# Two-layer modulated transformer block with windowed attention, matrix-memory mixing and FFNs

A Trainium2 kernel in raw Bass, and a series of changes to it. Each change is traced through the code, then its result is given.

Each engine runs its own instruction stream, and counting semaphores order the streams; the two layers are one `Fori` loop over `DEPTH`. Sync loads weight strips into two `w_raw` slots, the scalar engine rounds them to `w_hi`, GpSimd forms the remainder `w_lo`, and the tensor engine runs three passes per strip into PSUM. The vector engine takes each branch's output from PSUM, gates it and adds it to the resident `x`, while the scalar engine squares the new tiles for the next norm. Modulation vectors come in jobs: the first is done by tensor-engine matmuls on `ada_w`, the later ones by the vector engine in `ada_acc` during the FFN parts. Most work buffers are views of one `pool`, so regions are reused and semaphore counts keep their users on different engines apart.

## The kernel

This version passes the check below. Parts that the changes do not touch are left out, as marked.

~~~python
from contextlib import ExitStack
import concourse.bass as bass
from concourse import mybir
F32 = mybir.dt.float32
F32R = mybir.dt.float32r
ACT = mybir.ActivationFunctionType
ALU = mybir.AluOpType
AX_X = mybir.AxisListType.X
P = 128
D_MODEL = 1024
KT = D_MODEL // P
DEPTH = 2
GRID_W = 64
NLAT = 512
NCTX = 128
NTOK = NLAT + NCTX
ROWS = NLAT // GRID_W
H_A, HD_A = 8, 64
H_B, HD_B = 4, 128
D_FF = 2816
N_MOD = 9
EPS = 1e-6
# ... lines 23 to 25 left out
CH = NTOK // P
LCH = NLAT // P
FF_PARTS = (8, 8, 6)
assert sum(FF_PARTS) * P == D_FF
VW = HD_B + 1
ROWP = 36
FROW = 64
QB_KEY = (0, 64, 192, 256)
QB_KIND = (0, 1, 1, 2)
WIN = 256
NUNIT = H_A * CH
C_ID, C_BO, C_ON, C_ROT, C_MASK, C_RESET = 0, 128, 256, 384, 512, 768
C_EPS = C_RESET + NTOK
C_ONE = C_EPS + 1
N_CONST = C_ONE + 1
P_GQK, P_GHN, P_BG, P_M0 = 0, 2, 6, 7
N_PAR = 8
ROW_STEPS, ROW_ABS, ROW_M = 18, 1, 8
NUM_FWD, NUM_BWD = 9, 10
NUM_STEPS = H_B * (NUM_FWD + NUM_BWD)
JOBS = N_MOD // 3
JOB_W = 3 * D_MODEL
JOB_PARTS = JOB_W // 1024
JOB_T = JOB_W // P
FFN_PAIRS = D_FF // P + 3 * KT // 2
INA_PAIRS, INB_PAIRS, OB_PAIRS, Y_PAIRS, O_PAIRS = 6, 6, 2, 2 * KT, KT // 2
MIX_PAIRS = INA_PAIRS + INB_PAIRS + OB_PAIRS + Y_PAIRS + O_PAIRS
PAIRS = 2 * FFN_PAIRS + MIX_PAIRS
SPLITS = (PAIRS + 1, PAIRS)
BUF = PAIRS // 2
X_UPD = 2 * 3 * KT + KT
X_IN = 16
H_TILES = 4 * KT
def build(nc, io):
    with ExitStack() as ctx:
        def sb(name, shape, dt=F32):
            return ctx.enter_context(nc.sbuf_tensor(name, shape, dt))
        def sem(name):
            return ctx.enter_context(nc.semaphore(name))
# ... lines 65 to 82 left out
        eps = const[:, C_EPS:C_EPS + 1]
        def area(at, *shape):
            n = 1
            for s in shape:
                n *= s
            a = pool[:, at:at + n]
            if len(shape) == 2:
                return a.rearrange("p (a b) -> p a b", b=shape[1])
            if len(shape) == 3:
                return a.rearrange("p (a b c) -> p a b c", b=shape[1], c=shape[2])
            return a
        hx, sq, rstd = area(0, 2, NTOK), area(2 * NTOK, 2, NTOK), area(4 * NTOK, NTOK)
        sg, gt, ssum = area(5 * NTOK, 2, NTOK), area(7 * NTOK, 2, NTOK), area(9 * NTOK, NTOK)
        ada_acc, ada_w = area(6400, 2, JOB_W), area(6400 + 2 * JOB_W, JOB_PARTS, 1024)
        qkv = area(0, 12, NTOK)
        att = area(8 * NTOK, CH, H_A * HD_A)
        v_tok = area(7680, 8, 512)
        cache_v, cache_k = area(11776, 512), area(12288, 4, P)
        bias = area(12800, 6, 384)
        s_neg, p_att, p_t = area(15104, 2, 384), area(15872, 2, 384), area(16640, 2, 384)
        qsq, qrs = area(15104, 2, NTOK), area(16384, 1024)
# ... lines 104 to 128 left out
        bank = [ctx.enter_context(nc.psum_tensor(f"pair{b}", [P, 3, 512], F32)) for b in range(2)]
        m1 = ctx.enter_context(nc.psum_tensor("m1", [P, 512], F32))
        m2 = ctx.enter_context(nc.psum_tensor("m2", [P, 512], F32))
        pa, pb = bank
        def piece1(b):
            return bank[b][:, 0:2, 0:T1]
        def piece2(b):
            return bank[b][:, 2, :].rearrange("p (a b) -> p a b", b=T2)
        def by_column(ap):
            return ap.rearrange("p (c r) -> p r c", r=ROWS)
        def by_row(ap):
            return ap.rearrange("p (r c) -> p r c", c=GRID_W)
# ... lines 141 to 144 left out
        raw_free = [sem("raw_free0"), sem("raw_free1")]
        hi_ready = [sem("hi_ready0"), sem("hi_ready1")]
        lo_ready = [sem("lo_ready0"), sem("lo_ready1")]
        strip_done = [sem("strip_done0"), sem("strip_done1")]
        taken = [sem("taken0"), sem("taken1")]
        cond_ready = sem("cond_ready")
        ada_in = [sem(f"ada_in{j}") for j in range(JOB_PARTS)]
        ada_step = sem("ada_step")
        acc_zeroed, ada_summed, mods = sem("acc_zeroed"), sem("ada_summed"), sem("mods")
        sq_ready, ssum_step, ms_done = sem("sq_ready"), sem("ssum_step"), sem("ms_done")
        ln_done, rstd_ready = sem("ln_done"), sem("rstd_ready")
        h_scaled, h_hi_ready, h_lo_ready = (sem(s) for s in ("h_scaled", "h_hi_ready", "h_lo_ready"))
        cache_in = sem("cache_in")
        silu_done, g_hi_ready, g_lo_ready = (sem(s) for s in ("silu_done", "g_hi_ready", "g_lo_ready"))
# ... lines 159 to 181 left out
        INA = FFN_PAIRS
        INB = INA + INA_PAIRS
        OB = INB + INB_PAIRS
        YS = OB + OB_PAIRS
        OS = YS + Y_PAIRS
        F2 = OS + O_PAIRS
        def fills(l, pair):
            return l * BUF + pair // 2 + 1
        def filled(l, pair):
            return l * PAIRS + pair + 2
        def ada_steps(l, j):
            return l * (JOBS * KT) + (j + 1) * KT
        def row_of(n):
            return 32 * (n % 2) + n // 2
        def steps_before(l, n):
            return l * NUM_STEPS + (n // 2) * (NUM_FWD + NUM_BWD) + (n % 2) * NUM_FWD
        def at_views(dst, c):
            src = pa[:, c % 2, :]
            if c == LCH:
                return src.rearrange("p (f t) -> p f t", f=4), dst[:, 0:4, NLAT:NTOK]
            w = GRID_W // LCH
            return (src.rearrange("p (f c r) -> p f c r", f=4, r=ROWS),
                    dst[:, 0:4, 0:NLAT].rearrange("p f (r c) -> p f c r", r=ROWS)[:, :, c * w:(c + 1) * w, :])
        settled = sem("settled")
        def settle(eng):
            eng.sem_inc(settled, 1)
        block = ctx.enter_context(nc.Block())
        @block.sync
        def _(sp):
            for s in range(2):
                sp.sem_inc(raw_free[s], 1)
            def load(s, l, use, src):
                sp.wait_ge(raw_free[s], l * SPLITS[s] + use + 1)
                sp.dma_start(w_raw[:, s, 0:src.shape[-1]], src).then_inc(landed[s], 16)
            def stream(l, pairs, use, src):
                with sp.Fori(0, pairs) as i:
                    for s in range(2):
                        load(s, l, use[s] + i, src[l, bass.ds(i * 2 + s, 1), :, :].rearrange("a p n -> p (a n)"))
            def ada(n, at):
                for j in range(JOB_PARTS):
                    sp.wait_ge(ada_step, n * JOB_PARTS + (j + 1))
                    sp.dma_start(ada_w[:, j:j + 1, :], io["w_ada"][bass.ds(at, 1), :, j * 1024:(j + 1) * 1024]
                                 .rearrange("a p n -> p a n")).then_inc(ada_in[j], 16)
            def ffn(l, use, up, dn, dn_last, jobs):
                for f, n in enumerate(FF_PARTS):
                    first = sum(FF_PARTS[:f])
                    part, before = up[:, 2 * first:2 * (first + n)], [u + first + 4 * f for u in use]
                    if f < len(jobs):
                        with sp.Fori(0, KT) as i:
                            for s in range(2):
                                load(s, l, before[s] + i, part[l, bass.ds(i * 2 + s, 1), :, :]
                                     .rearrange("a p n -> p (a n)"))
                            ada(i + ada_steps(l, jobs[f]), i + (l * (JOBS * KT) + jobs[f] * KT))
                    else:
                        stream(l, n, before, part)
                    src = dn[:, f * KT:(f + 1) * KT] if f < 2 else dn_last
                    stream(l, KT // 2, [u + first + n + 4 * f for u in use], src)
            with sp.Fori(0, KT) as i:
                ada(i, i + (DEPTH * JOBS - 1) * KT)
            with sp.Fori(0, DEPTH) as l:
                ffn(l, (0, 0), io["up1"], io["dn1a"], io["dn1b"], (0, 1))
                stream(l, INA_PAIRS, (INA, INA), io["w_in"][:, 0:12])
                load(0, l, INB, io["wg"][bass.ds(l, 1)].rearrange("a p n -> p (a n)"))
                for s in range(2):
                    load(s, l, INB + 1 - s, io["w_in"][bass.ds(l, 1), 12 + s].rearrange("a p n -> p (a n)"))
                sp.wait_ge(h_lo_ready, l * H_TILES + KT + 1)
                sp.wait_ge(mods, l * (3 * JOBS) + 9)
                for h in range(H_A):
                    if h >= 2:
                        sp.wait_ge(s_taken, l * NUNIT + (h - 1) * CH)
                    sp.dma_start(bias[:, 3 * (h % 2):3 * (h % 2) + 3, :],
                                 io["bias"][bass.ds(l, 1), h].rearrange("a p k n -> p (a k) n")
# ... lines 254 to 262 left out
                             io["w_in"][l, bass.ds(d * 2 + 28 + s, 1), :, :].rearrange("a p n -> p (a n)"))
                    for s in range(2):
                        load(s, l, d * 2 + (YS + 2 - s),
                             io["w_pab"][l, bass.ds(d * 2 + s, 1), :, :].rearrange("a p n -> p (a n)"))
                stream(l, O_PAIRS, (OS + 1, OS), io["w_o"])
                sp.wait_ge(ht_lo, (l + 1) * CH)
                settle(sp)
                ffn(l, (F2 + 1, F2), io["up2"], io["dn2a"], io["dn2b"], (2,))
            sp.wait_ge(x_upd, X_IN + DEPTH * X_UPD)
            sp.dma_start(io["y"], x[:]).then_inc(out_done, 16)
            sp.wait_ge(out_done, 16)
            sp.wait_ge(kv_out, DEPTH * 32)
            sp.wait_ge(cout_out, DEPTH * 8 * 16)
            sp.wait_ge(m_out, DEPTH * 32)
        @block.gpsimd
        def _(po):
            def split_lo(s, l, n):
                po.wait_ge(hi_ready[s], l * SPLITS[s] + n + 1)
                nc.gpsimd.tensor_tensor(w_lo[:, s, :], w_raw[:, s, :], w_hi[:, s, :].bitcast(F32),
                                        ALU.subtract).then_inc(lo_ready[s], 1)
                po.wait_ge(lo_ready[s], l * SPLITS[s] + n + 1)
                po.sem_inc(raw_free[s], 1)
            with po.Fori(0, DEPTH) as l:
                with po.Fori(0, INB) as i:
                    for s in range(2):
                        split_lo(s, l, i)
                split_lo(0, l, INB)
                po.wait_ge(qk_normed, (l + 1) * 8)
                settle(po)
                po.dma_start(io["new_k"][bass.ds(l, 1)].rearrange("a p f t -> p (a f) t"),
                             qkv[:, 4:8, NLAT:NTOK]).then_inc(kv_out, 16)
                po.wait_ge(taken[1], fills(l, INB - 1) + 1)
                settle(po)
                po.dma_start(io["new_v"][bass.ds(l, 1)].rearrange("a p f t -> p (a f) t"),
                             qkv[:, 8:12, NLAT:NTOK]).then_inc(kv_out, 16)
                for s in range(2):
                    split_lo(s, l, INB + 1 - s)
                po.wait_ge(at_done, (l + 1) * CH)
                settle(po)
                po.dma_start(pool[:, 10260:10260 + NTOK + NLAT], io["rope"]).then_inc(rope_in, 16)
                with po.Fori(1, INB_PAIRS) as i:
                    for s in range(2):
                        split_lo(s, l, i + INB + 1 - s)
                for s in range(2):
                    split_lo(s, l, OB + 1 - s)
                po.wait_ge(row_step, l * ROW_STEPS + ROW_M)
                settle(po)
                po.dma_start(io["new_m"][bass.ds(l, 1), 0].rearrange("a h o -> (a h) o"),
                             row_m[0:H_B, NTOK - 1:NTOK]).then_inc(m_out, 16)
                po.dma_start(io["new_m"][bass.ds(l, 1), 1].rearrange("a h o -> (a h) o"),
                             row_m[32:32 + H_B, NLAT:NLAT + 1]).then_inc(m_out, 16)
                for n in range(2 * H_B):
                    if n < 2:
                        po.wait_ge(cols_done, (l + 1) * 2)
                        po.wait_ge(row_step, (l + 1) * ROW_STEPS)
                    else:
                        po.wait_ge(inter_done, l * 8 + n - 1)
                    settle(po)
                    po.dma_start(c_seq[n % 2][:, 0:1, :], io["state_c"][bass.ds(l, 1), :, n, :]
                                 .rearrange("a p n -> p a n")).then_inc(c_in[n % 2], 16)
                    if n >= 1:
                        po.wait_ge(cout_ready, l * 8 + n)
                        settle(po)
                        po.dma_start(io["new_c"][bass.ds(l, 1), :, n - 1, :].rearrange("a p n -> p a n"),
                                     c_out[:, (n - 1) % 2:(n - 1) % 2 + 1, :]).then_inc(cout_out, 16)
                po.wait_ge(cout_ready, l * 8 + 8)
                settle(po)
                po.dma_start(io["new_c"][bass.ds(l, 1), :, 7, :].rearrange("a p n -> p a n"),
                             c_out[:, 1:2, :]).then_inc(cout_out, 16)
                with po.Fori(1, PAIRS - OB) as i:
                    for s in range(2):
                        split_lo(s, l, i + OB + 1 - s)
        @block.scalar
        def _(ac):
            ac.dma_start(const[:], io["const"]).then_inc(const_in, 16)
            ac.dma_start(cond[:], io["cond"]).then_inc(const_in, 16)
            ac.dma_start(job_par[:], io["job_par"]).then_inc(const_in, 16)
            ac.dma_start(x[:], io["x"]).then_inc(x_upd, X_IN)
            for s in range(2):
                ac.sem_inc(strip_done[s], 1)
                ac.sem_inc(taken[s], 1)
            ac.wait_ge(const_in, 48)
            nc.scalar.activation(cond[:], cond[:], ACT.Silu).then_inc(cond_ready, 1)
            def split_hi(s, l, n):
                ac.wait_ge(strip_done[s], l * SPLITS[s] + n + 1)
                ac.wait_ge(landed[s], (l * SPLITS[s] + n) * 16 + 16)
                nc.scalar.activation(w_hi[:, s, :], w_raw[:, s, :], ACT.Copy).then_inc(hi_ready[s], 1)
            def squares(n, done, pair):
                for k in (2 * pair, 2 * pair + 1):
                    if done is not None:
                        ac.wait_ge(x_upd, done + (k + 1))
                    if k >= 3:
                        ac.wait_ge(ssum_step, n * (KT - 1) + (k - 2))
                    nc.scalar.activation(sq[:, k % 2, :] if k else ssum, x[:, k, :], ACT.Square).then_inc(sq_ready, 1)
            def norm(l, i):
                n = l * 3 + i
                ac.wait_ge(ms_done, n + 1)
                nc.scalar.activation(rstd[:, 0:T1], m1[:, 0:T1], ACT.Ln, bias=eps).then_inc(ln_done, 1)
                nc.scalar.activation(rstd[:, T1:NTOK], m2[:, 0:T2], ACT.Ln, bias=eps).then_inc(ln_done, 1)
                ac.wait_ge(ln_done, n * 2 + 2)
                nc.scalar.activation(rstd, rstd, ACT.Exp, scale=-0.5).then_inc(rstd_ready, 1)
                for k in range(KT):
                    ac.wait_ge(h_scaled, n * KT + (k + 1))
                    for g, cols in ((0, slice(0, NLAT)), (1, slice(NLAT, NTOK))):
                        ins = nc.scalar.activation(h_hi[:, k, cols], hx[:, k % 2, cols], ACT.Identity,
                                                   bias=mod[:, 3 * i * KT + k, g:g + 1])
                    ins.then_inc(h_hi_ready, 1)
            def last_pairs(l, at, n, done, next_splits=True):
                for i in range(KT // 2):
                    if i < KT // 2 - 1 or next_splits:
                        for s in range(2):
                            split_hi(s, l, at[s] + i)
                    squares(n, done, i)
            def ffn(l, base, split, j, last):
                for f, n in enumerate(FF_PARTS):
                    first = sum(FF_PARTS[:f])
                    at = base + first + 4 * f
                    with ac.Fori(0, n // 2) as q:
                        for b in range(2):
                            for s in range(2):
                                split_hi(s, l, q * 2 + (at + b + 1 + (split if s == 0 else 0)))
                            ac.wait_ge(strip_done[1], q * 2 + filled(l, at + b))
                            nc.scalar.activation(sg[:, b, 0:T1], bank[b][:, 0, 0:T1], ACT.Silu)
                            nc.scalar.activation(sg[:, b, T1:NTOK], bank[b][:, 2, 0:T2], ACT.Silu)\
                                .then_inc(silu_done, 1)
                            ac.wait_ge(taken[b], q + (fills(l, at + b) + 1))
                            nc.scalar.activation(g_hi[:, bass.ds(q * 2 + b, 1), :],
                                                 gt[:, b:b + 1, :], ACT.Copy).then_inc(g_hi_ready, 1)
                    at += n
                    if f < 2:
                        with ac.Fori(0, KT // 2) as i:
                            for s in range(2):
                                split_hi(s, l, i + (at + 1 + (split if s == 0 else 0)))
                    else:
                        last_pairs(l, (at + 1 + split, at + 1), l * 3 + 1 + 2 * j,
                                   l * X_UPD + X_IN + (2, 6)[j] * KT, not last)
            def q_rs(l, t):
                nc.scalar.activation(qrs[:, 0:NLAT], m1[:], ACT.Ln, bias=eps).then_inc(qln_done, 1)
                nc.scalar.activation(qrs[:, NLAT:NTOK], m2[:, 0:NCTX], ACT.Ln, bias=eps).then_inc(qln_done, 1)
                ac.wait_ge(qln_done, (l * 8 + t) * 2 + 2)
                nc.scalar.activation(qrs[:, 0:NTOK], qrs[:, 0:NTOK], ACT.Exp, scale=-0.5).then_inc(qrs_ready, 1)
            ac.wait_ge(x_upd, X_IN)
            for p in range(KT // 2):
                squares(0, None, p)
            with ac.Fori(0, DEPTH) as l:
                ac.wait_ge(x_upd, l * X_UPD + X_IN)
                ac.dma_start(par[:], io["par"][bass.ds(l, 1)].rearrange("a p n -> p (a n)")).then_inc(par_in, 16)
                for s in range(2):
                    split_hi(s, l, 0)
                norm(l, 0)
                ffn(l, F1, 0, 0, False)
                norm(l, 1)
                ac.wait_ge(mods, l * (3 * JOBS) + 9)
                ac.dma_start(cache_v, io["cache_v"][bass.ds(l, 1)].rearrange("a p n -> p (a n)")).then_inc(cache_in, 16)
                ac.dma_start(cache_k, io["cache_k"][bass.ds(l, 1)].rearrange("a p f n -> p (a f) n")).then_inc(cache_in, 16)
# ... lines 418 to 472 left out
                ac.wait_ge(cols_done, l * 2 + 2)
                nc.scalar.activation(col[:, 0, :], m1[:, 0:180], ACT.Copy).then_inc(cols_ready, 1)
                nc.scalar.activation(col[:, 1, :], m1[:, 180:360], ACT.Exp).then_inc(cols_ready, 1)
                nc.scalar.activation(small[:, 8:48], m1[:, 360:400], ACT.Exp).then_inc(cols_ready, 1)
                nc.scalar.activation(col[:, 2, :], m2[:, 0:180], ACT.Exp).then_inc(cols_ready, 1)
                nc.scalar.activation(col[:, 3, :], m2[:, 180:360], ACT.Exp, scale=-1.0).then_inc(cols_ready, 1)
                ac.wait_ge(cols_ready, l * 5 + 5)
                for n in range(2 * H_B):
# ... lines 481 to 515 left out
                    nc.scalar.activation(h_hi[:, k, :], y[:, k, :], ACT.Copy).then_inc(h_hi_ready, 1)
                last_pairs(l, (OS + 2, OS + 1), l * 3 + 2, l * X_UPD + X_IN + 3 * KT)
                norm(l, 2)
                ffn(l, F2, 1, 1, True)
        @block.tensor
        def _(pe):
            def passes(s, k, t, out1, out2, xh, xl, begin, end, shared=False):
                w = slice(k * P, (k + 1) * P)
                for j, (a, b) in enumerate(((w_hi, xh), (w_hi, xl), (w_lo, xh))):
                    first, last = begin and j == 0, end and j == 2
                    nc.tensor.matmul(out1, a[:, s, w], b[:, t, 0:T1], start=first, stop=last)
                    mm = nc.tensor.matmul(out2, a[:, s, w], b[:, t, T1:NTOK], start=first and not (shared and s == 1),
                                          stop=last and not (shared and s == 0))
                return mm
            def strip(s, l, n, out1, out2, xh, xl, tiles):
                pe.wait_ge(lo_ready[s], l * SPLITS[s] + n + 1)
                for k, t in enumerate(tiles):
                    mm = passes(s, k, t, out1, out2, xh, xl, k == 0, k == len(tiles) - 1)
                mm.then_inc(strip_done[s], 1)
            def pair(l, at, pos, xh, xl, tiles, ready=None, extra=0, q=0, tiles1=None):
# ... lines 536 to 542 left out
                    return
                for s in range(2):
                    pe.wait_ge(lo_ready[s], l * SPLITS[s] + before[s] + 1)
                for k in tiles:
                    pe.wait_ge(h_lo_ready, ready + (k + 1))
                    for s in range(2):
                        mm = passes(s, k, k, *out[s], xh, xl, k == 0, k == len(tiles) - 1, True)
                        if k == len(tiles) - 1:
                            mm.then_inc(strip_done[s], 1)
            def pairs(l, at, count, xh, xl, tiles, ready=None, extra=0):
                settle(pe)
                if ready is not None:
                    for b in range(2):
                        pair(l, at + b, b, xh, xl, tiles, None if b else ready, extra)
                with pe.Fori(0 if ready is None else 1, count // 2) as q:
                    for b in range(2):
                        pair(l, at + b, b, xh, xl, tiles, None, extra, q)
            def norm(l, i):
                n = l * 3 + i
                pe.wait_ge(ssum_step, n * (KT - 1) + (KT - 1))
                nc.tensor.matmul(m1[:, 0:T1], mean_ones, ssum[:, 0:T1], start=True, stop=True)
                nc.tensor.matmul(m2[:, 0:T2], mean_ones, ssum[:, T1:NTOK], start=True, stop=True).then_inc(ms_done, 1)
            def modulation(job):
                pe.wait_ge(ada_step, job * (KT * JOB_PARTS) + (KT * JOB_PARTS + JOB_PARTS))
                settle(pe)
                for t in range(JOB_T):
                    for g in range(2):
                        mm = nc.tensor.matmul(m1[:, 2 * t + g:2 * t + g + 1], ada_acc[:, g, t * P:(t + 1) * P], one,
                                              start=True, stop=True)
                mm.then_inc(ada_summed, 1)
            def ffn(l, base, extra, j, jobs):
                for f, n in enumerate(FF_PARTS):
                    at = base + sum(FF_PARTS[:f]) + 4 * f
                    pairs(l, at, n, h_hi, h_lo, range(KT), None if f else l * H_TILES + (0, 3 * KT)[j], extra)
                    pe.wait_ge(g_lo_ready, (l * 2 + j) * (D_FF // P) + sum(FF_PARTS[:f + 1]) + 2)
                    pairs(l, at + n, KT // 2, g_hi, g_lo, range(n), None, extra)
                    if f < len(jobs):
                        if f:
                            pe.wait_ge(mods, l * (3 * JOBS) + 3 * jobs[f] + 3)
                        modulation(l * JOBS + (jobs[f] + 1))
            pe.wait_ge(const_in, 48)
            pe.wait_ge(cond_ready, 1)
            for k in range(KT):
                for j in range(JOB_PARTS):
                    pe.wait_ge(ada_in[j], k * 16 + 16)
                    for t in range(JOB_T // JOB_PARTS):
                        at, edge = j * (JOB_T // JOB_PARTS) + t, (k, j, t)
                        mm = nc.tensor.matmul(m1[:, 2 * at:2 * at + 2], ada_w[:, j, t * P:(t + 1) * P], cond[:, k, :],
                                              start=edge == (0, 0, 0), stop=edge == (KT - 1, JOB_PARTS - 1, JOB_T // JOB_PARTS - 1))
                    mm.then_inc(ada_step, 1)
            pe.sem_inc(ada_summed, 1)
            with pe.Fori(0, DEPTH) as l:
                pe.wait_ge(mods, l * (3 * JOBS) + 3)
                norm(l, 0)
                ffn(l, F1, 0, 0, (0, 1))
                pe.wait_ge(mods, l * (3 * JOBS) + 9)
                norm(l, 1)
                pairs(l, INA, INA_PAIRS, h_hi, h_lo, range(KT), l * H_TILES + KT)
# ... lines 601 to 622 left out
                def scores(u):
# ... lines 624 to 632 left out
                    k = cache_k[hp, h // 2, :] if qb < LCH else qkv[hp, 4 + h // 2, NLAT:NTOK]
                    nc.tensor.matmul(out[:, WIN:384], q, k, start=True, stop=True).then_inc(s_done, 1)
                def parts(u):
                    return range(3) if u % CH < LCH else range(2, 3)
                def turn(u):
                    n = l * NUNIT + u
                    pe.wait_ge(p_ready, n + 1)
                    if u == 0:
                        pe.wait_ge(vt_taken, l * 8 + 8)
                    if u >= 2:
                        pe.wait_ge(pt_taken, n - 1)
                    out = (pa[:, 2, :], pb[:, 0, :])[u % 2]
                    for j in parts(u):
                        mm = nc.tensor.transpose(out[:, j * P:(j + 1) * P], p_att[:, u % 2, j * P:(j + 1) * P], ident)
                    mm.then_inc(pt_done, 1)
# ... lines 648 to 772 left out
                norm(l, 2)
                ffn(l, F2, 1, 1, (2,))
        @block.vector
        def _(dv):
            dv.sem_inc(g_lo_ready, 2)
            dv.sem_inc(ty_step, 1)
            dv.sem_inc(ada_step, JOB_PARTS)
            dv.wait_ge(const_in, 48)
            def norm(l, i):
                n, m = (l * 3 + i) * KT, l * H_TILES + (0, KT, 3 * KT)[i]
                both = ((0, slice(0, NLAT)), (1, slice(NLAT, NTOK)))
                dv.wait_ge(rstd_ready, l * 3 + i + 1)
                def low(k):
                    dv.wait_ge(h_hi_ready, m + k + 1)
                    for g, cols in both:
                        ins = nc.vector.scalar_tensor_tensor(h_lo[:, k, cols], hx[:, k % 2, cols],
                                                             mod[:, 3 * i * KT + k, g:g + 1],
                                                             h_hi[:, k, cols].bitcast(F32), ALU.add, ALU.subtract)
                    ins.then_inc(h_lo_ready, 1)
                for k in range(KT):
                    if k >= 2:
                        dv.wait_ge(h_lo_ready, m + k - 1)
                    for g, cols in both:
                        ins = nc.vector.scalar_tensor_tensor(hx[:, k % 2, cols], x[:, k, cols], mod_a[:, i, k, g:g + 1],
                                                             rstd[:, cols], ALU.mult, ALU.mult)
                    ins.then_inc(h_scaled, 1)
                    if k >= 1:
                        low(k - 1)
                low(KT - 1)
            def sum_squares(n, pair):
                for k in (2 * pair, 2 * pair + 1):
                    if k == 0:
                        continue
                    dv.wait_ge(sq_ready, n * KT + (k + 1))
                    if k >= 2:
                        dv.wait_ge(ssum_step, n * (KT - 1) + (k - 1))
                    nc.vector.tensor_tensor(ssum, ssum, sq[:, k % 2, :], ALU.add).then_inc(ssum_step, 1)
            def zero_acc(job):
                nc.vector.memset(ada_acc, 0.0).then_inc(acc_zeroed, 1)
                dv.wait_ge(acc_zeroed, job)
            def ada(n, k):
                for j in range(JOB_PARTS):
                    dv.wait_ge(ada_in[j], n * 16 + 16)
                    dv.wait_ge(ada_step, n * JOB_PARTS + (j + 1))
                    for g in range(2):
                        cols = slice(j * 1024, (j + 1) * 1024)
                        ins = nc.vector.scalar_tensor_tensor(ada_acc[:, g:g + 1, cols], ada_w[:, j:j + 1, :],
                                                             cond[:, bass.ds(k, 1), g:g + 1].rearrange("p a b -> p (a b)"),
                                                             ada_acc[:, g:g + 1, cols], ALU.mult, ALU.add)
                    ins.then_inc(ada_step, 1)
            def modulation(job, i, at):
                dv.wait_ge(ada_summed, job + 1)
                nc.vector.tensor_tensor(mod[:, i * JOB_T:(i + 1) * JOB_T, :],
                                        m1[:, 0:2 * JOB_T].rearrange("p (j g) -> p j g", g=2),
                                        job_par[:, bass.ds(at, JOB_T), None].broadcast_to([P, JOB_T, 2]),
                                        ALU.add).then_inc(mods, 1)
                dv.wait_ge(mods, job * 3 + 1)
                nc.vector.scalar_tensor_tensor(
                    mod_a[:, i], mod[:, (3 * i + 1) * KT:(3 * i + 2) * KT, :], 1.0,
                    job_par[:, bass.ds(at + JOB_T, KT), None].broadcast_to([P, KT, 2]), ALU.add, ALU.mult).then_inc(mods, 1)
                nc.vector.tensor_scalar(gate[:, i], mod[:, (3 * i + 2) * KT:(3 * i + 3) * KT, :],
                                        1.0 if i == 1 else 0.5, None, ALU.mult).then_inc(mods, 1)
                dv.wait_ge(mods, job * 3 + 3)
            def add_to_x(l, at, done, which, q=0):
                b = at % 2
                dv.wait_ge(strip_done[1], q * 2 + filled(l, at))
                dv.wait_ge(x_upd, done)
                for s in range(2):
                    t = done_tile(q, b, s)
                    end = s * T2 + NLAT - T1
                    for g, cols, ps in ((0, slice(0, T1), bank[b][:, s:s + 1, 0:T1]),
                                        (0, slice(T1, NLAT), bank[b][:, 2:3, s * T2:end]),
                                        (1, slice(NLAT, NTOK), bank[b][:, 2:3, end:(s + 1) * T2])):
                        ins = nc.vector.scalar_tensor_tensor(x[:, t, cols], ps, gate_at(which, t, g), x[:, t, cols],
                                                             ALU.mult, ALU.add)
                    ins.then_inc(x_upd, 1)
                dv.wait_ge(x_upd, done + 2)
                dv.sem_inc(taken[b], 1)
            def done_tile(q, b, s):
                return bass.ds(q * 4 + (2 * b + s), 1)
            def gate_at(which, t, g):
                return gate[:, which, t, g]
            def add_pairs(l, at, done, which, n=None):
                if n is not None:
                    for p in range(KT // 2):
                        if p >= 1:
                            sum_squares(n, p - 1)
                        add_to_x(l, at + p % 2, done + 2 * p, which, p // 2)
                    sum_squares(n, KT // 2 - 1)
                    return
                settle(dv)
                with dv.Fori(0, KT // 4) as q:
                    for b in range(2):
                        add_to_x(l, at + b, q * 4 + (done + 2 * b), which, q)
            def ffn(l, base, j, jobs):
                step = JOB_T + KT
                for f, n in enumerate(FF_PARTS):
                    first = sum(FF_PARTS[:f])
                    at = base + first + 4 * f
                    if f < len(jobs):
                        zero_acc(l * JOBS + (jobs[f] + 1))
                    settle(dv)
                    with dv.Fori(0, n // 2) as q:
                        for b in range(2):
                            if f < len(jobs):
                                ada(q * 2 + (b + ada_steps(l, jobs[f])), q * 2 + b)
                            done = q * 2 + (l * 2 + j) * (D_FF // P) + (first + b)
                            dv.wait_ge(silu_done, done + 1)
                            dv.wait_ge(g_lo_ready, done + 1)
                            nc.vector.tensor_tensor(gt[:, b, 0:T1], sg[:, b, 0:T1], bank[b][:, 1, 0:T1], ALU.mult)
                            nc.vector.tensor_tensor(gt[:, b, T1:NTOK], sg[:, b, T1:NTOK], bank[b][:, 2, T2:2 * T2],
                                                    ALU.mult).then_inc(taken[b], 1)
                            dv.wait_ge(g_hi_ready, done + 1)
                            nc.vector.tensor_tensor(g_lo[:, bass.ds(q * 2 + b, 1), :], gt[:, b:b + 1, :],
                                                    g_hi[:, bass.ds(q * 2 + b, 1), :].bitcast(F32), ALU.subtract)\
                                .then_inc(g_lo_ready, 1)
                    add_pairs(l, at + n, l * X_UPD + (X_IN + (0, 4 * KT)[j] + f * KT), 2 * j,
                              l * 3 + 1 + 2 * j if f == 2 else None)
                    if f < len(jobs):
                        job = jobs[f]
                        modulation(l * JOBS + (job + 1), (job + 1) % JOBS, l * (JOBS * step) + job * step)
            dv.wait_ge(cond_ready, 1)
            dv.wait_ge(ada_step, JOB_PARTS * (KT + 1))
            modulation(0, 0, (DEPTH * JOBS - 1) * (JOB_T + KT))
            for p in range(KT // 2):
                sum_squares(0, p)
            with dv.Fori(0, DEPTH) as l:
                norm(l, 0)
                ffn(l, F1, 0, (0, 1))
                norm(l, 1)
                dv.wait_ge(par_in, l * 16 + 16)
                with dv.Fori(0, INA_PAIRS // 2) as q:
                    for b in range(2):
                        dv.wait_ge(strip_done[1], q * 2 + filled(l, INA + b))
                        for s in range(2):
                            dst = by_column(qkv[:, bass.ds(q * 4 + (2 * b + s), 1), 0:NLAT].rearrange("p a n -> p (a n)"))
                            end = s * T2 + NLAT - T1
                            nc.vector.tensor_copy(dst[:, 0:R1, :], by_row(bank[b][:, s, 0:T1]))
                            nc.vector.tensor_copy(dst[:, R1:ROWS, :], by_row(bank[b][:, 2, s * T2:end]))
                        nc.vector.tensor_copy(qkv[:, bass.ds(q * 4 + 2 * b, 2), NLAT:NTOK],
                                              piece2(b)[:, :, NLAT - T1:T2]).then_inc(taken[b], 1)
                gr = slice(0, FROW + ROWP)
                dv.wait_ge(strip_done[0], l * SPLITS[0] + INB + 2)
# ... lines 916 to 927 left out
                for u in range(NUNIT + 2):
                    n = l * NUNIT + u
                    if u < NUNIT:
# ... lines 931 to 938 left out
                        nc.vector.tensor_tensor_reduce(s_neg[:, u % 2, lo:384], pa[:, u % 2, lo:384],
                                                       bias[:, 3 * (h % 2) + kind, lo:384], -1.0, 3.0e38,
                                                       ALU.add, ALU.min, stat[:, 0, u:u + 1]).then_inc(s_taken, 1)
                    if 1 <= u <= NUNIT:
                        dv.wait_ge(p_ready, n)
                        nc.vector.reciprocal(stat[:, 2, u - 1:u], stat[:, 1, u - 1:u]).then_inc(rinv_ready, 1)
                    if u >= 2:
                        v = u - 2
# ... lines 947 to 953 left out
                for c in range(CH):
                    dv.wait_ge(at_hi, l * CH + c + 1)
                    src, dst = at_views(g_lo, c)
                    nc.vector.tensor_tensor(dst, src, at_views(g_hi, c)[1].bitcast(F32), ALU.subtract).then_inc(at_lo, 1)
                with dv.Fori(0, INB_PAIRS // 2) as q:
                    for b in range(2):
                        dv.wait_ge(strip_done[1], q * 2 + filled(l, INB + b))
                        nc.vector.tensor_copy(qkv[:, bass.ds(q * 4 + 2 * b, 2), 0:T1], piece1(b))
                        nc.vector.tensor_copy(qkv[:, bass.ds(q * 4 + 2 * b, 2), T1:NTOK], piece2(b)).then_inc(taken[b], 1)
                dv.wait_ge(rope_in, l * 16 + 16)
                for t in range(8):
# ... lines 965 to 979 left out
                at = [l * ROW_STEPS]
                def step(ins):
                    ins.then_inc(row_step, 1)
                    at[0] = at[0] + 1
                    dv.wait_ge(row_step, at[0])
# ... lines 985 to 988 left out
                for c in range(CH):
                    dv.wait_ge(kt_done, l * CH + c + 1)
                    v.tensor_copy(k_tok[:, c, :], (pa[:, 2, :], pb[:, 0, :])[c % 2]).then_inc(kt_taken, 1)
                dv.wait_ge(row_act, l * 2 + 2)
                step(v.scalar_tensor_tensor(row_lf[r0, :], row_gate[fr, :], 0.0, row_exp[fr, :], ALU.min, ALU.subtract))
# ... lines 994 to 1011 left out
                def chunks(ap):
                    return ap.rearrange("p (c t) -> p c t", t=P)
# ... lines 1014 to 1021 left out
                for n in range(2 * H_B):
# ... lines 1023 to 1029 left out
                    v.tensor_tensor(chunks(wt[:, 0:NLAT]), chunks(pa[:, 2, :]), mk.broadcast_to([P, LCH, P]), ALU.add)\
                        .then_inc(mb_taken, 1)
                    v.tensor_tensor(wt[:, NLAT:NTOK], pb[:, 0, 0:P], mask[:, back, :], ALU.add).then_inc(mb_taken, 1)
                    if n >= 1:
                        dv.wait_ge(upd_done, g)
                    v.tensor_tensor(kw, k_tok[:, :, h * P:(h + 1) * P],
                                    gcols[:, 2, :, r:r + 1].broadcast_to([P, CH, P]), ALU.mult).then_inc(kw_ready, 1)
                    dv.wait_ge(upd_done, g + 1)
                    dv.wait_ge(c_in[n % 2], (l * 4 + n // 2) * 16 + 16)
# ... lines 1039 to 1095 left out
                def h_low(c):
                    dv.wait_ge(ht_hi, l * CH + c + 1)
                    v.tensor_tensor(g_lo[:, 4:8, c * P:(c + 1) * P], hbt[:, c % 2, :].rearrange("p (f t) -> p f t", f=4),
                                    g_hi[:, 4:8, c * P:(c + 1) * P].bitcast(F32), ALU.subtract).then_inc(ht_lo, 1)
# ... lines 1100 to 1126 left out
def kernel(x_prompt, x_sample, cache_k, cache_v, state_C, state_n, state_m, c, c_ctx,
# ... lines 1128 to 1132 left out
    A = np.asarray
    f32 = np.float32
    def strips(w):
        w = A(w)
        l, k, n = w.shape
        return w.reshape(l, k // P, P, n // P, P).transpose(0, 3, 2, 1, 4).reshape(l, n // P, P, k)
    def columns(v, tiles):
        v = A(v)
        return v.reshape(v.shape[0], -1, tiles, P).transpose(0, 3, 1, 2).reshape(v.shape[0], P, -1)
    def interleave(a, b):
        return np.stack([a, b], axis=2).reshape(a.shape[0], -1, *a.shape[2:])
    def up(w):
        s = strips(w)
        return interleave(s[:, :D_FF // P], s[:, D_FF // P:])
    def down(w):
        w, out, r = A(w), [], 0
        for n in FF_PARTS:
            out.append(strips(w[:, r:r + n * P]))
            r += n * P
        return np.concatenate(out[:2], axis=1), out[2]
# ... lines 1153 to 1161 left out
    par[:, :, P_GQK] = np.tile(A(g_qn), (1, 2))
    par[:, :, P_GQK + 1] = np.tile(A(g_kn), (1, 2))
# ... lines 1164 to 1194 left out
    rope[:, :NLAT] = np.tile(np.cos(ang).T, (2, 1))
    rope[:, NLAT:NTOK] = 1.0
    rope[:, NTOK:] = np.tile(np.sin(ang).T, (2, 1))
# ... lines 1198 to 1227 left out
    for name, a in arrays.items():
        a = np.ascontiguousarray(a)
        feed[f"in_{name}"] = a
        io[name] = nc.dram_tensor(f"in_{name}", a.shape, F32, kind="ExternalInput").ap()
    for name, shape in outs.items():
        io[name] = nc.dram_tensor(f"out_{name}", shape, F32, kind="ExternalOutput").ap()
# ... lines 1234 to 1236 left out
    def cache(a):
        return a.transpose(0, 3, 2, 1).reshape(1, DEPTH, NCTX, H_A, HD_A)
# ... lines 1239 to 1244 left out
~~~

## The check

Each version is built for the chip and then run in the instruction-level simulator with its race detector on. The run must end, and the outputs must be finite and agree with the reference within bounds. A version can fail by a data race (a PSUM bank conflict among them), a semaphore race, a deadlock, NaN or inf, wrong values, a read of memory that it has not written, or a refusal by the build. The simulator fills memory that was never written with NaN and refuses most reads of bytes that still belong to an earlier tile.

## Change 1, to the kernel above

~~~diff
--- before.py
+++ after.py
@@ -94,6 +94,7 @@
         hx, sq, rstd = area(0, 2, NTOK), area(2 * NTOK, 2, NTOK), area(4 * NTOK, NTOK)
         sg, gt, ssum = area(5 * NTOK, 2, NTOK), area(7 * NTOK, 2, NTOK), area(9 * NTOK, NTOK)
         ada_acc, ada_w = area(6400, 2, JOB_W), area(6400 + 2 * JOB_W, JOB_PARTS, 1024)
+        ada_w0 = area(6400, 3, JOB_W)
         qkv = area(0, 12, NTOK)
         att = area(8 * NTOK, CH, H_A * HD_A)
         v_tok = area(7680, 8, 512)
@@ -236,8 +237,13 @@
                         stream(l, n, before, part)
                     src = dn[:, f * KT:(f + 1) * KT] if f < 2 else dn_last
                     stream(l, KT // 2, [u + first + n + 4 * f for u in use], src)
-            with sp.Fori(0, KT) as i:
-                ada(i, i + (DEPTH * JOBS - 1) * KT)
+            for k in range(KT):
+                for j in range(JOB_PARTS):
+                    if k >= 3:
+                        sp.wait_ge(ada_step, (k - 2) * JOB_PARTS + (j + 1))
+                    cols = slice(j * 1024, (j + 1) * 1024)
+                    sp.dma_start(ada_w0[:, k % 3, cols], io["w_ada"][(DEPTH * JOBS - 1) * KT + k, :, cols]
+                                 ).then_inc(ada_in[j], 16)
             with sp.Fori(0, DEPTH) as l:
                 ffn(l, (0, 0), io["up1"], io["dn1a"], io["dn1b"], (0, 1))
                 stream(l, INA_PAIRS, (INA, INA), io["w_in"][:, 0:12])
@@ -587,7 +593,7 @@
                     pe.wait_ge(ada_in[j], k * 16 + 16)
                     for t in range(JOB_T // JOB_PARTS):
                         at, edge = j * (JOB_T // JOB_PARTS) + t, (k, j, t)
-                        mm = nc.tensor.matmul(m1[:, 2 * at:2 * at + 2], ada_w[:, j, t * P:(t + 1) * P], cond[:, k, :],
+                        mm = nc.tensor.matmul(m1[:, 2 * at:2 * at + 2], ada_w0[:, k % 3, at * P:(at + 1) * P], cond[:, k, :],
                                               start=edge == (0, 0, 0), stop=edge == (KT - 1, JOB_PARTS - 1, JOB_T // JOB_PARTS - 1))
                     mm.then_inc(ada_step, 1)
             pe.sem_inc(ada_summed, 1)
@@ -901,6 +907,7 @@
                 ffn(l, F1, 0, (0, 1))
                 norm(l, 1)
                 dv.wait_ge(par_in, l * 16 + 16)
+                settle(dv)
                 with dv.Fori(0, INA_PAIRS // 2) as q:
                     for b in range(2):
                         dv.wait_ge(strip_done[1], q * 2 + filled(l, INA + b))
~~~

The first modulation job's weights now load through an unrolled loop into `ada_w0`, a ring of three rows laid over `ada_acc` and `ada_w`, and a `settle(dv)` is added. Two things are to be checked: whether `ada_in[j]` reaching `k * 16 + 16` means that row `k`'s own part has landed, and whether the `ada_step` wait for `k >= 3` covers the matmuls that last read that slot.

For row `k` and part `j`, sync issues one load into `ada_w0[:, k % 3, cols]` that ends in `.then_inc(ada_in[j], 16)`. Its wait stands under `if k >= 3:`, so rows 0, 1 and 2 go out back to back, and three transfers of part 0 can be in flight on `ada_in[0]`. The tensor engine's `pe.wait_ge(ada_in[j], k * 16 + 16)` asks for 16 at row 0. The Trainium skill's page "DMA: Bandwidth & Descriptors" says that transfers in flight on one semaphore can fill each other's count. Increments of rows 1 and 2 can open row 0's wait while row 0 is incomplete.

At `k = 3` the `ada_step` wait asks for `4 + j`. The vector engine raises 3, so at least `j + 1` tensor increments have come and row 0's part has been read. Nine tensor increments can now precede that raise, so the update that meets 4 is not fixed, a second race. The tensor engine reaches its `ada_in[0]` wait before its first `ada_step` increment, so that semaphore race is met first.

Verdict: it fails with a semaphore race.

Result: the version failed with a semaphore race.

~~~text
SemaphoreRace: PE (I-3427) waits for semaphore $116 ada_in0 >= 16, which can be met by SP (I-54) (incremented it to 16) and also by SP (I-60) (incremented it to 48): on hardware the wait may pass after either.
~~~

## Change 2, to the kernel above

~~~diff
--- before.py
+++ after.py
@@ -94,6 +94,7 @@
         hx, sq, rstd = area(0, 2, NTOK), area(2 * NTOK, 2, NTOK), area(4 * NTOK, NTOK)
         sg, gt, ssum = area(5 * NTOK, 2, NTOK), area(7 * NTOK, 2, NTOK), area(9 * NTOK, NTOK)
         ada_acc, ada_w = area(6400, 2, JOB_W), area(6400 + 2 * JOB_W, JOB_PARTS, 1024)
+        ada_w0 = area(6400 + 2 * JOB_W, 2, JOB_W)
         qkv = area(0, 12, NTOK)
         att = area(8 * NTOK, CH, H_A * HD_A)
         v_tok = area(7680, 8, 512)
@@ -148,7 +149,9 @@
         strip_done = [sem("strip_done0"), sem("strip_done1")]
         taken = [sem("taken0"), sem("taken1")]
         cond_ready = sem("cond_ready")
+        first_in = [sem(f"first_in{j}") for j in range(2 * JOB_PARTS)]
         ada_in = [sem(f"ada_in{j}") for j in range(JOB_PARTS)]
+        first_dv, first_pe = sem("first_dv"), sem("first_pe")
         ada_step = sem("ada_step")
         acc_zeroed, ada_summed, mods = sem("acc_zeroed"), sem("ada_summed"), sem("mods")
         sq_ready, ssum_step, ms_done = sem("sq_ready"), sem("ssum_step"), sem("ms_done")
@@ -236,8 +239,16 @@
                         stream(l, n, before, part)
                     src = dn[:, f * KT:(f + 1) * KT] if f < 2 else dn_last
                     stream(l, KT // 2, [u + first + n + 4 * f for u in use], src)
-            with sp.Fori(0, KT) as i:
-                ada(i, i + (DEPTH * JOBS - 1) * KT)
+            for k in range(KT):
+                for j in range(JOB_PARTS):
+                    if k >= 2:
+                        if j < JOB_PARTS - 1:
+                            sp.wait_ge(first_dv, (k - 2) * (JOB_PARTS - 1) + (j + 1))
+                        else:
+                            sp.wait_ge(first_pe, k - 1)
+                    cols = slice(j * 1024, (j + 1) * 1024)
+                    sp.dma_start(ada_w0[:, k % 2, cols], io["w_ada"][(DEPTH * JOBS - 1) * KT + k, :, cols]
+                                 ).then_inc(first_in[k % 2 * JOB_PARTS + j], 16)
             with sp.Fori(0, DEPTH) as l:
                 ffn(l, (0, 0), io["up1"], io["dn1a"], io["dn1b"], (0, 1))
                 stream(l, INA_PAIRS, (INA, INA), io["w_in"][:, 0:12])
@@ -565,7 +576,9 @@
             def modulation(job):
                 pe.wait_ge(ada_step, job * (KT * JOB_PARTS) + (KT * JOB_PARTS + JOB_PARTS))
                 settle(pe)
-                for t in range(JOB_T):
+                sum_partitions(JOB_T)
+            def sum_partitions(tiles):
+                for t in range(tiles):
                     for g in range(2):
                         mm = nc.tensor.matmul(m1[:, 2 * t + g:2 * t + g + 1], ada_acc[:, g, t * P:(t + 1) * P], one,
                                               start=True, stop=True)
@@ -582,15 +595,17 @@
                         modulation(l * JOBS + (jobs[f] + 1))
             pe.wait_ge(const_in, 48)
             pe.wait_ge(cond_ready, 1)
+            j, tiles = JOB_PARTS - 1, JOB_T // JOB_PARTS
             for k in range(KT):
-                for j in range(JOB_PARTS):
-                    pe.wait_ge(ada_in[j], k * 16 + 16)
-                    for t in range(JOB_T // JOB_PARTS):
-                        at, edge = j * (JOB_T // JOB_PARTS) + t, (k, j, t)
-                        mm = nc.tensor.matmul(m1[:, 2 * at:2 * at + 2], ada_w[:, j, t * P:(t + 1) * P], cond[:, k, :],
-                                              start=edge == (0, 0, 0), stop=edge == (KT - 1, JOB_PARTS - 1, JOB_T // JOB_PARTS - 1))
-                    mm.then_inc(ada_step, 1)
-            pe.sem_inc(ada_summed, 1)
+                pe.wait_ge(first_in[k % 2 * JOB_PARTS + j], k // 2 * 16 + 16)
+                for t in range(tiles):
+                    at = j * tiles + t
+                    mm = nc.tensor.matmul(m1[:, 2 * at:2 * at + 2], ada_w0[:, k % 2, at * P:(at + 1) * P], cond[:, k, :],
+                                          start=k == 0 and t == 0, stop=k == KT - 1 and t == tiles - 1)
+                mm.then_inc(first_pe, 1)
+            pe.wait_ge(first_dv, KT * (JOB_PARTS - 1))
+            pe.wait_ge(first_pe, KT)
+            sum_partitions(j * tiles)
             with pe.Fori(0, DEPTH) as l:
                 pe.wait_ge(mods, l * (3 * JOBS) + 3)
                 norm(l, 0)
@@ -776,7 +791,6 @@
         def _(dv):
             dv.sem_inc(g_lo_ready, 2)
             dv.sem_inc(ty_step, 1)
-            dv.sem_inc(ada_step, JOB_PARTS)
             dv.wait_ge(const_in, 48)
             def norm(l, i):
                 n, m = (l * 3 + i) * KT, l * H_TILES + (0, KT, 3 * KT)[i]
@@ -809,10 +823,10 @@
                     nc.vector.tensor_tensor(ssum, ssum, sq[:, k % 2, :], ALU.add).then_inc(ssum_step, 1)
             def zero_acc(job):
                 nc.vector.memset(ada_acc, 0.0).then_inc(acc_zeroed, 1)
-                dv.wait_ge(acc_zeroed, job)
+                dv.wait_ge(acc_zeroed, job + 1)
             def ada(n, k):
                 for j in range(JOB_PARTS):
-                    dv.wait_ge(ada_in[j], n * 16 + 16)
+                    dv.wait_ge(ada_in[j], n * 16 + (16 - 16 * KT))
                     dv.wait_ge(ada_step, n * JOB_PARTS + (j + 1))
                     for g in range(2):
                         cols = slice(j * 1024, (j + 1) * 1024)
@@ -891,9 +905,20 @@
                     if f < len(jobs):
                         job = jobs[f]
                         modulation(l * JOBS + (job + 1), (job + 1) % JOBS, l * (JOBS * step) + job * step)
+            zero_acc(0)
             dv.wait_ge(cond_ready, 1)
-            dv.wait_ge(ada_step, JOB_PARTS * (KT + 1))
+            for k in range(KT):
+                for j in range(JOB_PARTS - 1):
+                    dv.wait_ge(first_in[k % 2 * JOB_PARTS + j], k // 2 * 16 + 16)
+                    if k >= 1:
+                        dv.wait_ge(first_dv, (k - 1) * (JOB_PARTS - 1) + (j + 1))
+                    cols = slice(j * 1024, (j + 1) * 1024)
+                    for g in range(2):
+                        ins = nc.vector.scalar_tensor_tensor(ada_acc[:, g, cols], ada_w0[:, k % 2, cols], cond[:, k, g:g + 1],
+                                                             ada_acc[:, g, cols], ALU.mult, ALU.add)
+                    ins.then_inc(first_dv, 1)
             modulation(0, 0, (DEPTH * JOBS - 1) * (JOB_T + KT))
+            dv.sem_inc(ada_step, JOB_PARTS * (KT + 1))
             for p in range(KT // 2):
                 sum_squares(0, p)
             with dv.Fori(0, DEPTH) as l:
@@ -901,6 +926,7 @@
                 ffn(l, F1, 0, (0, 1))
                 norm(l, 1)
                 dv.wait_ge(par_in, l * 16 + 16)
+                settle(dv)
                 with dv.Fori(0, INA_PAIRS // 2) as q:
                     for b in range(2):
                         dv.wait_ge(strip_done[1], q * 2 + filled(l, INA + b))
~~~

The first modulation job is split: the vector engine accumulates two column parts in `ada_acc`, the tensor engine the third in `m1`, from a two-slot `ada_w0`. Two things are to be checked: whether the third part's finished sums in `m1` survive the `start=True` matmuls of `sum_partitions`, and whether the single `ada_step` raise and the shifted `ada_in` threshold give later jobs the counts they await.

The third part covers tiles 16 to 23, so columns 32 to 47 of `m1`. One `start` at `k == 0 and t == 0` opens it, and its 64 matmuls are finished when `pe.wait_ge(first_pe, KT)` passes. `sum_partitions(j * tiles)` then writes columns 0 to 31, one `start=True` matmul each. The Trainium skill's page "PSUM — Partial Sum Buffer" states that such a matmul clears the bank's written bits and leaves the data. Nothing in this job adds to columns 32 to 47 afterwards, so the sums stand when `ada_summed` reaches 1 and the vector engine reads `m1[:, 0:2 * JOB_T]`.

`dv.sem_inc(ada_step, JOB_PARTS * (KT + 1))` adds 27 after `modulation(0, ...)`. The next job starts at `n = 8`, where sync waits for 25, 26 and 27, so its loads follow every read of `ada_w0`. Only those loads raise `ada_in`, and `8 * 16 + (16 - 16 * KT)` is 16, the first of them. The tensor engine's `modulation(1)` waits for 24 + 27 = 51, which is the raise plus 24 vector increments. The ring is covered too: the six `first_in` semaphores give each slot and part its own, and row `k` loads a part after `first_dv` or `first_pe` has counted row `k - 2`'s read of it.

Verdict: it passes the check.

Result: the version passed the check.

## Change 3, to the kernel above

~~~diff
--- before.py
+++ after.py
@@ -94,6 +94,7 @@
         hx, sq, rstd = area(0, 2, NTOK), area(2 * NTOK, 2, NTOK), area(4 * NTOK, NTOK)
         sg, gt, ssum = area(5 * NTOK, 2, NTOK), area(7 * NTOK, 2, NTOK), area(9 * NTOK, NTOK)
         ada_acc, ada_w = area(6400, 2, JOB_W), area(6400 + 2 * JOB_W, JOB_PARTS, 1024)
+        ada_w0 = area(6400, 3, JOB_W)
         qkv = area(0, 12, NTOK)
         att = area(8 * NTOK, CH, H_A * HD_A)
         v_tok = area(7680, 8, 512)
@@ -148,7 +149,9 @@
         strip_done = [sem("strip_done0"), sem("strip_done1")]
         taken = [sem("taken0"), sem("taken1")]
         cond_ready = sem("cond_ready")
+        first_in = [sem(f"first_in{j}") for j in range(3 * JOB_PARTS)]
         ada_in = [sem(f"ada_in{j}") for j in range(JOB_PARTS)]
+        first_used = sem("first_used")
         ada_step = sem("ada_step")
         acc_zeroed, ada_summed, mods = sem("acc_zeroed"), sem("ada_summed"), sem("mods")
         sq_ready, ssum_step, ms_done = sem("sq_ready"), sem("ssum_step"), sem("ms_done")
@@ -236,8 +239,13 @@
                         stream(l, n, before, part)
                     src = dn[:, f * KT:(f + 1) * KT] if f < 2 else dn_last
                     stream(l, KT // 2, [u + first + n + 4 * f for u in use], src)
-            with sp.Fori(0, KT) as i:
-                ada(i, i + (DEPTH * JOBS - 1) * KT)
+            for k in range(KT):
+                for j in range(JOB_PARTS):
+                    if k >= 3:
+                        sp.wait_ge(ada_step, (k - 2) * JOB_PARTS + (j + 1))
+                    cols = slice(j * 1024, (j + 1) * 1024)
+                    sp.dma_start(ada_w0[:, k % 3, cols], io["w_ada"][(DEPTH * JOBS - 1) * KT + k, :, cols]
+                                 ).then_inc(first_in[k % 3 * JOB_PARTS + j], 16)
             with sp.Fori(0, DEPTH) as l:
                 ffn(l, (0, 0), io["up1"], io["dn1a"], io["dn1b"], (0, 1))
                 stream(l, INA_PAIRS, (INA, INA), io["w_in"][:, 0:12])
@@ -584,10 +592,10 @@
             pe.wait_ge(cond_ready, 1)
             for k in range(KT):
                 for j in range(JOB_PARTS):
-                    pe.wait_ge(ada_in[j], k * 16 + 16)
+                    pe.wait_ge(first_in[k % 3 * JOB_PARTS + j], k // 3 * 16 + 16)
                     for t in range(JOB_T // JOB_PARTS):
                         at, edge = j * (JOB_T // JOB_PARTS) + t, (k, j, t)
-                        mm = nc.tensor.matmul(m1[:, 2 * at:2 * at + 2], ada_w[:, j, t * P:(t + 1) * P], cond[:, k, :],
+                        mm = nc.tensor.matmul(m1[:, 2 * at:2 * at + 2], ada_w0[:, k % 3, at * P:(at + 1) * P], cond[:, k, :],
                                               start=edge == (0, 0, 0), stop=edge == (KT - 1, JOB_PARTS - 1, JOB_T // JOB_PARTS - 1))
                     mm.then_inc(ada_step, 1)
             pe.sem_inc(ada_summed, 1)
@@ -812,7 +820,7 @@
                 dv.wait_ge(acc_zeroed, job)
             def ada(n, k):
                 for j in range(JOB_PARTS):
-                    dv.wait_ge(ada_in[j], n * 16 + 16)
+                    dv.wait_ge(ada_in[j], n * 16 + (16 - 16 * KT))
                     dv.wait_ge(ada_step, n * JOB_PARTS + (j + 1))
                     for g in range(2):
                         cols = slice(j * 1024, (j + 1) * 1024)
@@ -901,6 +909,7 @@
                 ffn(l, F1, 0, (0, 1))
                 norm(l, 1)
                 dv.wait_ge(par_in, l * 16 + 16)
+                settle(dv)
                 with dv.Fori(0, INA_PAIRS // 2) as q:
                     for b in range(2):
                         dv.wait_ge(strip_done[1], q * 2 + filled(l, INA + b))
~~~

The first modulation job's weights now pass through a three-row `ada_w0` with one `first_in` semaphore per slot and part, and `ada` lowers its `ada_in` threshold. Two things are to be checked: whether each `first_in` wait is met only by the transfer into that slot for row `k`, and whether `ada_in`, now counting only later jobs, matches `n * 16 + (16 - 16 * KT)` from their first `n`.

`first_in` has nine semaphores, so rows 0 to 2 share none. Row `k + 3` loads after `ada_step` reaches `3 * (k + 1) + j + 1`. The vector engine adds 3 of that, so the tensor engine has finished row `k`'s part `j`, past its `first_in` wait. Each such wait has one possible transfer. Later jobs start at `n = 8`, where `n * 16 + (16 - 16 * KT)` is 16, their first load.

`ada_step` itself has two sources. `dv.sem_inc(ada_step, JOB_PARTS)` adds 3, and nothing orders it against the tensor engine's `mm.then_inc(ada_step, 1)`. Rows 0 to 2 load without waiting on it, so nine tensor increments can come before the raise.

Sync's wait at `k = 3`, `j = 0` asks for 4. The raise with one tensor increment meets it, and so do four tensor increments alone; nothing holds the fourth, from row 1, behind that wait. Either of two unordered updates can open it, a semaphore race. On a chip 4 still needs one tensor increment, so the slot is safe and only the checker's rule is broken.

Verdict: it fails with a semaphore race.

Result: the version failed with a semaphore race.

~~~text
SemaphoreRace: PE (I-3461) increments semaphore 129:ada_step from 6 to 7 and is not ordered after SP (I-64)'s wait for it >= 4, which can be met by DVE (I-9816) (incremented it to 3) and also by this update: on hardware the wait may pass after either.
~~~

## Change 4, to the kernel above

~~~diff
--- before.py
+++ after.py
@@ -266,7 +266,6 @@
                              io["w_pab"][l, bass.ds(d * 2 + s, 1), :, :].rearrange("a p n -> p (a n)"))
                 stream(l, O_PAIRS, (OS + 1, OS), io["w_o"])
                 sp.wait_ge(ht_lo, (l + 1) * CH)
-                settle(sp)
                 ffn(l, (F2 + 1, F2), io["up2"], io["dn2a"], io["dn2b"], (2,))
             sp.wait_ge(x_upd, X_IN + DEPTH * X_UPD)
             sp.dma_start(io["y"], x[:]).then_inc(out_done, 16)
@@ -349,8 +348,7 @@
                 nc.scalar.activation(w_hi[:, s, :], w_raw[:, s, :], ACT.Copy).then_inc(hi_ready[s], 1)
             def squares(n, done, pair):
                 for k in (2 * pair, 2 * pair + 1):
-                    if done is not None:
-                        ac.wait_ge(x_upd, done + (k + 1))
+                    ac.wait_ge(x_upd, done + (k + 1))
                     if k >= 3:
                         ac.wait_ge(ssum_step, n * (KT - 1) + (k - 2))
                     nc.scalar.activation(sq[:, k % 2, :] if k else ssum, x[:, k, :], ACT.Square).then_inc(sq_ready, 1)
@@ -401,9 +399,8 @@
                 nc.scalar.activation(qrs[:, NLAT:NTOK], m2[:, 0:NCTX], ACT.Ln, bias=eps).then_inc(qln_done, 1)
                 ac.wait_ge(qln_done, (l * 8 + t) * 2 + 2)
                 nc.scalar.activation(qrs[:, 0:NTOK], qrs[:, 0:NTOK], ACT.Exp, scale=-0.5).then_inc(qrs_ready, 1)
-            ac.wait_ge(x_upd, X_IN)
             for p in range(KT // 2):
-                squares(0, None, p)
+                squares(0, X_IN - KT, p)
             with ac.Fori(0, DEPTH) as l:
                 ac.wait_ge(x_upd, l * X_UPD + X_IN)
                 ac.dma_start(par[:], io["par"][bass.ds(l, 1)].rearrange("a p n -> p (a n)")).then_inc(par_in, 16)
@@ -519,13 +516,12 @@
                 ffn(l, F2, 1, 1, True)
         @block.tensor
         def _(pe):
-            def passes(s, k, t, out1, out2, xh, xl, begin, end, shared=False):
+            def passes(s, k, t, out1, out2, xh, xl, begin, end):
                 w = slice(k * P, (k + 1) * P)
                 for j, (a, b) in enumerate(((w_hi, xh), (w_hi, xl), (w_lo, xh))):
                     first, last = begin and j == 0, end and j == 2
                     nc.tensor.matmul(out1, a[:, s, w], b[:, t, 0:T1], start=first, stop=last)
-                    mm = nc.tensor.matmul(out2, a[:, s, w], b[:, t, T1:NTOK], start=first and not (shared and s == 1),
-                                          stop=last and not (shared and s == 0))
+                    mm = nc.tensor.matmul(out2, a[:, s, w], b[:, t, T1:NTOK], start=first, stop=last)
                 return mm
             def strip(s, l, n, out1, out2, xh, xl, tiles):
                 pe.wait_ge(lo_ready[s], l * SPLITS[s] + n + 1)
@@ -546,7 +542,7 @@
                 for k in tiles:
                     pe.wait_ge(h_lo_ready, ready + (k + 1))
                     for s in range(2):
-                        mm = passes(s, k, k, *out[s], xh, xl, k == 0, k == len(tiles) - 1, True)
+                        mm = passes(s, k, k, *out[s], xh, xl, k == 0, k == len(tiles) - 1)
                         if k == len(tiles) - 1:
                             mm.then_inc(strip_done[s], 1)
             def pairs(l, at, count, xh, xl, tiles, ready=None, extra=0):
@@ -582,15 +578,7 @@
                         modulation(l * JOBS + (jobs[f] + 1))
             pe.wait_ge(const_in, 48)
             pe.wait_ge(cond_ready, 1)
-            for k in range(KT):
-                for j in range(JOB_PARTS):
-                    pe.wait_ge(ada_in[j], k * 16 + 16)
-                    for t in range(JOB_T // JOB_PARTS):
-                        at, edge = j * (JOB_T // JOB_PARTS) + t, (k, j, t)
-                        mm = nc.tensor.matmul(m1[:, 2 * at:2 * at + 2], ada_w[:, j, t * P:(t + 1) * P], cond[:, k, :],
-                                              start=edge == (0, 0, 0), stop=edge == (KT - 1, JOB_PARTS - 1, JOB_T // JOB_PARTS - 1))
-                    mm.then_inc(ada_step, 1)
-            pe.sem_inc(ada_summed, 1)
+            modulation(0)
             with pe.Fori(0, DEPTH) as l:
                 pe.wait_ge(mods, l * (3 * JOBS) + 3)
                 norm(l, 0)
@@ -809,7 +797,7 @@
                     nc.vector.tensor_tensor(ssum, ssum, sq[:, k % 2, :], ALU.add).then_inc(ssum_step, 1)
             def zero_acc(job):
                 nc.vector.memset(ada_acc, 0.0).then_inc(acc_zeroed, 1)
-                dv.wait_ge(acc_zeroed, job)
+                dv.wait_ge(acc_zeroed, job + 1)
             def ada(n, k):
                 for j in range(JOB_PARTS):
                     dv.wait_ge(ada_in[j], n * 16 + 16)
@@ -857,10 +845,9 @@
                     for p in range(KT // 2):
                         if p >= 1:
                             sum_squares(n, p - 1)
-                        add_to_x(l, at + p % 2, done + 2 * p, which, p // 2)
+                        add_to_x(l, at + p, done + 2 * p, which, p // 2)
                     sum_squares(n, KT // 2 - 1)
                     return
-                settle(dv)
                 with dv.Fori(0, KT // 4) as q:
                     for b in range(2):
                         add_to_x(l, at + b, q * 4 + (done + 2 * b), which, q)
@@ -871,7 +858,6 @@
                     at = base + first + 4 * f
                     if f < len(jobs):
                         zero_acc(l * JOBS + (jobs[f] + 1))
-                    settle(dv)
                     with dv.Fori(0, n // 2) as q:
                         for b in range(2):
                             if f < len(jobs):
@@ -891,8 +877,9 @@
                     if f < len(jobs):
                         job = jobs[f]
                         modulation(l * JOBS + (job + 1), (job + 1) % JOBS, l * (JOBS * step) + job * step)
-            dv.wait_ge(cond_ready, 1)
-            dv.wait_ge(ada_step, JOB_PARTS * (KT + 1))
+            zero_acc(0)
+            with dv.Fori(0, KT) as i:
+                ada(i, i)
             modulation(0, 0, (DEPTH * JOBS - 1) * (JOB_T + KT))
             for p in range(KT // 2):
                 sum_squares(0, p)
~~~

The first modulation job moves to the vector engine's `ada`, the `shared` flags and several `settle` calls go, and waits in `squares` and `add_pairs` change. Two things are to be checked: whether the vector engine's reads of `cond` are ordered after the `Silu` that rewrites it, and whether `add_to_x`, given `at + p` and `p // 2`, waits on `strip_done[1]` for its own pair and no later one.

The scalar engine rewrites `cond` in place by `nc.scalar.activation(cond[:], cond[:], ACT.Silu).then_inc(cond_ready, 1)` after `ac.wait_ge(const_in, 48)`. The vector engine goes from its own `dv.wait_ge(const_in, 48)` to `zero_acc(0)` and `ada(i, i)`, which takes `cond[:, bass.ds(k, 1), g:g + 1]` as its scalar. Its waits on that path are on `acc_zeroed`, its own memset; on `ada_in`, sync's loads; and on `ada_step`, first its own raise of 3. None counts the `Silu`, since `dv.wait_ge(cond_ready, 1)` is gone. `const_in` at 48 releases both engines, so the product can take raw `cond`: a data race.

`add_to_x` waits for `q * 2 + filled(l, at)`. With `at + p` and `p // 2`, the four pairs wait for offsets 0, 1, 4 and 5. After the first FFN, offset 4 belongs to `pairs(l, INA, ...)`, which the tensor engine issues after `norm(l, 1)`, and that norm needs squares of tiles this very call must still update. This second fault is a deadlock, but the first job's `ada` runs before any FFN.

Verdict: it fails with a data race.

Result: the version failed with a data race.

~~~text
RaceCondition: Single-core race (core 0)
READ(cond) without proper synchronization with prior op WRITE(cond) which is Activation instruction #5, but this READ is only synchronized with Activation instructions through #0.
Prior Instruction I-1332 : ACT Activation wait:S[const_in]>=48 out=[dt.float32@cond_set:[[16, 128], [1, 16]]] in=[dt.float32@cond_set:[[16, 128], [1, 16]], 0, 1, 0] func=ActivationFunctionType.Silu  update:S[cond_ready]++1
[cut]
~~~

## Change 5, to the kernel above

~~~diff
--- before.py
+++ after.py
@@ -94,6 +94,7 @@
         hx, sq, rstd = area(0, 2, NTOK), area(2 * NTOK, 2, NTOK), area(4 * NTOK, NTOK)
         sg, gt, ssum = area(5 * NTOK, 2, NTOK), area(7 * NTOK, 2, NTOK), area(9 * NTOK, NTOK)
         ada_acc, ada_w = area(6400, 2, JOB_W), area(6400 + 2 * JOB_W, JOB_PARTS, 1024)
+        ada_w0 = area(6400, 3, JOB_W)
         qkv = area(0, 12, NTOK)
         att = area(8 * NTOK, CH, H_A * HD_A)
         v_tok = area(7680, 8, 512)
@@ -148,7 +149,9 @@
         strip_done = [sem("strip_done0"), sem("strip_done1")]
         taken = [sem("taken0"), sem("taken1")]
         cond_ready = sem("cond_ready")
+        first_in = [sem(f"first_in{j}") for j in range(3 * JOB_PARTS)]
         ada_in = [sem(f"ada_in{j}") for j in range(JOB_PARTS)]
+        first_used = sem("first_used")
         ada_step = sem("ada_step")
         acc_zeroed, ada_summed, mods = sem("acc_zeroed"), sem("ada_summed"), sem("mods")
         sq_ready, ssum_step, ms_done = sem("sq_ready"), sem("ssum_step"), sem("ms_done")
@@ -236,8 +239,13 @@
                         stream(l, n, before, part)
                     src = dn[:, f * KT:(f + 1) * KT] if f < 2 else dn_last
                     stream(l, KT // 2, [u + first + n + 4 * f for u in use], src)
-            with sp.Fori(0, KT) as i:
-                ada(i, i + (DEPTH * JOBS - 1) * KT)
+            for k in range(KT):
+                for j in range(JOB_PARTS):
+                    if k >= 3:
+                        sp.wait_ge(ada_step, (k - 2) * JOB_PARTS + (j + 1))
+                    cols = slice(j * 1024, (j + 1) * 1024)
+                    sp.dma_start(ada_w0[:, k % 3, cols], io["w_ada"][(DEPTH * JOBS - 1) * KT + k, :, cols]
+                                 ).then_inc(ada_in[j], 16)
             with sp.Fori(0, DEPTH) as l:
                 ffn(l, (0, 0), io["up1"], io["dn1a"], io["dn1b"], (0, 1))
                 stream(l, INA_PAIRS, (INA, INA), io["w_in"][:, 0:12])
@@ -587,7 +595,7 @@
                     pe.wait_ge(ada_in[j], k * 16 + 16)
                     for t in range(JOB_T // JOB_PARTS):
                         at, edge = j * (JOB_T // JOB_PARTS) + t, (k, j, t)
-                        mm = nc.tensor.matmul(m1[:, 2 * at:2 * at + 2], ada_w[:, j, t * P:(t + 1) * P], cond[:, k, :],
+                        mm = nc.tensor.matmul(m1[:, 2 * at:2 * at + 2], ada_w0[:, k % 3, at * P:(at + 1) * P], cond[:, k, :],
                                               start=edge == (0, 0, 0), stop=edge == (KT - 1, JOB_PARTS - 1, JOB_T // JOB_PARTS - 1))
                     mm.then_inc(ada_step, 1)
             pe.sem_inc(ada_summed, 1)
@@ -901,6 +909,7 @@
                 ffn(l, F1, 0, (0, 1))
                 norm(l, 1)
                 dv.wait_ge(par_in, l * 16 + 16)
+                settle(dv)
                 with dv.Fori(0, INA_PAIRS // 2) as q:
                     for b in range(2):
                         dv.wait_ge(strip_done[1], q * 2 + filled(l, INA + b))
~~~

The first modulation job's weights load into a three-row ring, `ada_w0`, counted on the existing `ada_in`; `first_in` and `first_used` are declared, and a `settle(dv)` is added. Two things are to be checked: whether each `ada_in[j]` wait identifies row `k`'s transfer among those in flight, and whether `zero_acc` and the next `ada` loads touch the bytes under `ada_w0` only after its last reads.

The loads end in `.then_inc(ada_in[j], 16)`; the declared `first_in` does not count them. Rows 0 to 2 pass no wait, so three transfers of part 0 can be in flight together on `ada_in[0]`. Row 0's read follows `pe.wait_ge(ada_in[j], k * 16 + 16)`, a threshold of 16. The Trainium skill's page "DMA: Bandwidth & Descriptors" says the 16 arrives from engines that finish independently. Eight increments from row 0 and eight from row 1 make 16 with neither row landed, so the wait identifies no row: a semaphore race.

`zero_acc` clears columns 6400 to 12543, slots 0 and 1, after the vector engine's wait for 27, the raise of 3 plus all 24 tensor increments. The next loads fill slot 2 after `25 + j`, so at least `22 + j` tensor increments; its last reader, row 5, gives number `16 + j`. Both are covered. The raise is unordered against the first nine tensor increments, which makes sync's wait for 4 ambiguous too, but the `ada_in[0]` wait precedes all of those increments.

Verdict: it fails with a semaphore race.

Result: the version failed with a semaphore race.

~~~text
SemaphoreRace: PE (I-3427) waits for semaphore $125 ada_in0 >= 16, which can be met by SP (I-54) (incremented it to 16) and also by SP (I-60) (incremented it to 48): on hardware the wait may pass after either.
~~~
